# A change to a kernel

A Trainium2 kernel in Tile for eight cores. Each change is traced through the code before it is run; then its result is given, and at the end why.

## The inputs

From the reference program:

~~~python
D_MODEL = 1024
BATCH = 1
SEQ = 512
DEPTH = 2
N_META = 16
CHUNK = 128
PAD = (-N_META) % CHUNK
RET_HEADS = 4
RET_DK = 48
RET_DV = 96
RET_QK = RET_HEADS * RET_DK
RET_W = RET_HEADS * RET_DV
POOL_WINDOWS = (2, 4, 8, 16)
POOL_GROUP = 64
POOL_W = len(POOL_WINDOWS) * POOL_GROUP
FOX_HEADS = 6
FOX_DH = 64
FOX_W = FOX_HEADS * FOX_DH
D_MIX = RET_W + POOL_W + FOX_W
IN_SPLITS = (RET_QK, RET_QK, RET_W, RET_W, POOL_W, FOX_W, FOX_W, FOX_W, FOX_HEADS)
D_IN = sum(IN_SPLITS)
D_FF = -(-8 * D_MODEL // (3 * 256)) * 256
ROPE_BASE = 10000.0
LN_EPS = 1e-5
NEG_INF = -1e30
ALPHA = (2.0 * DEPTH) ** 0.25
BETA = (8.0 * DEPTH) ** -0.25
kernel_name = 'hymba_style_retention_pool_fox_deepnorm'
_drawn_inputs = setup_float32
def setup_float32(seed: int = 0) -> dict:
    key = jax.random.key(0)
    ks = jax.random.split(key, 20)
    f32 = jnp.float32
    x = jax.random.normal(ks[0], (BATCH, SEQ, D_MODEL), f32)
    meta = jax.random.normal(ks[1], (N_META, D_MODEL), f32)
    ln_emb_g = 1.0 + 0.01 * jax.random.normal(ks[2], (D_MODEL,), f32)
    ln_emb_b = 0.01 * jax.random.normal(ks[3], (D_MODEL,), f32)
    w_in = jax.random.normal(ks[4], (DEPTH, D_MODEL, D_IN), f32) * D_MODEL ** -0.5
    b_f = jax.random.uniform(ks[5], (DEPTH, FOX_HEADS), f32, 1.0, 4.0)
    ret_gn_g = 1.0 + 0.01 * jax.random.normal(ks[6], (DEPTH, RET_W), f32)
    pool_w = jax.random.normal(ks[7], (DEPTH, len(POOL_WINDOWS), POOL_GROUP, POOL_GROUP), f32) * POOL_GROUP ** -0.5
    pool_scale = 1.0 + 0.1 * jax.random.normal(ks[8], (DEPTH, POOL_W), f32)
    w_out = jax.random.normal(ks[9], (DEPTH, D_MIX, D_MODEL), f32) * (D_MIX ** -0.5) * BETA
    ln1_g = 1.0 + 0.01 * jax.random.normal(ks[10], (DEPTH, D_MODEL), f32)
    ln1_b = 0.01 * jax.random.normal(ks[11], (DEPTH, D_MODEL), f32)
    w_ffn1 = jax.random.normal(ks[12], (DEPTH, D_MODEL, D_FF), f32) * D_MODEL ** -0.5
    w_ffn3 = jax.random.normal(ks[13], (DEPTH, D_MODEL, D_FF), f32) * D_MODEL ** -0.5
    w_ffn2 = jax.random.normal(ks[14], (DEPTH, D_FF, D_MODEL), f32) * (D_FF ** -0.5) * BETA
    ln2_g = 1.0 + 0.01 * jax.random.normal(ks[15], (DEPTH, D_MODEL), f32)
    ln2_b = 0.01 * jax.random.normal(ks[16], (DEPTH, D_MODEL), f32)
    return {'x': x, 'meta': meta, 'ln_emb_g': ln_emb_g, 'ln_emb_b': ln_emb_b,
            'w_in': w_in, 'b_f': b_f, 'ret_gn_g': ret_gn_g, 'pool_w': pool_w,
            'pool_scale': pool_scale, 'w_out': w_out, 'ln1_g': ln1_g, 'ln1_b': ln1_b,
            'w_ffn1': w_ffn1, 'w_ffn3': w_ffn3, 'w_ffn2': w_ffn2,
            'ln2_g': ln2_g, 'ln2_b': ln2_b}
def setup_float32(seed=0):
    import zlib
    import numpy as np
    out = dict(_drawn_inputs(seed))
    spreads = {}
    factors = {'ln_emb_g': 5.024,
     'ln_emb_b': 5.38,
     'ret_gn_g': 8.0,
     'ln1_g': 3.896,
     'ln1_b': 3.778,
     'ln2_g': 3.724,
     'ln2_b': 3.998}
    for name, (base, spread) in spreads.items():
        noise = np.random.default_rng([zlib.crc32(name.encode()), seed]).standard_normal(out[name].shape)
        drawn = base * np.exp(spread * noise) if base else spread * noise
        out[name] = __import__('jax').numpy.asarray(drawn.astype(out[name].dtype))
    for name, factor in factors.items():
        out[name] = (out[name] * factor).astype(out[name].dtype)
    return out
def setup_inputs():
    return {k: jnp.asarray(v).astype(jnp.bfloat16) for k, v in setup_float32(0).items()}
~~~

## The kernel

This version passes the check below.

~~~python
import numpy as np
import ml_dtypes
from concourse import mybir
import concourse.bass as bass
BF = mybir.dt.bfloat16
HF = mybir.dt.float16
F32 = mybir.dt.float32
AF = mybir.ActivationFunctionType
OP = mybir.AluOpType
AX = mybir.AxisListType
D = 1024
NM = 16
L = 528
ALPHA = 4.0 ** 0.25
EPS = 1e-5
NEG = -1e30
OQR, OKR, OVR, OGR, OU, OQF, OKF, OVF, OFL = 0, 192, 384, 768, 1152, 1408, 1792, 2176, 2560
def input_shard_spec():
    S = ("core_a", "core_b", "hbm")
    return {
        "meta": (S, None),
        "w_ffn1": (None, None, S),
        "w_ffn3": (None, None, S),
        "w_ffn2": (None, S, None),
    }
def _pack(sections):
    off, o = {}, 0
    for name, a in sections:
        off[name] = (o, a.shape[-1])
        o += a.shape[-1]
    return off, o
def _consts():
    bf = ml_dtypes.bfloat16
    com = []
    com.append(("I16", np.eye(128, dtype=np.float32)))
    com.append(("aI", np.eye(128, dtype=np.float32) * ALPHA))
    com.append(("ones", np.full((128, 128), 1.0 / D, np.float32)))
    i = np.arange(128)
    cb = [("I", np.eye(128, dtype=np.float32))]
    cb.append(("cm", np.where(i[None, :] <= i[:, None], 0.0, NEG).astype(np.float32)))
    cb.append(("cmT", np.where(i[:, None] <= i[None, :], 0.0, NEG).astype(np.float32)))
    R = np.zeros((128, 128), np.float32)
    for b in (0, 64):
        for a in range(24):
            R[b + a, b + a + 24] = -1.0
            R[b + 24 + a, b + a] = 1.0
    com.append(("RT", np.ascontiguousarray(R.T)))
    inv = 10000.0 ** (-np.arange(24, dtype=np.float32) / 24)
    ang = np.arange(L, dtype=np.float32)[None, :] * inv[:, None]
    cos = np.zeros((128, L), np.float32)
    sin = np.zeros((128, L), np.float32)
    for b in (0, 24, 64, 88):
        cos[b:b + 24] = np.cos(ang)
        sin[b:b + 24] = np.sin(ang)
    com.append(("cos", cos))
    com.append(("sin", sin))
    Gm = np.zeros((128, 64), np.float32)
    Gm[0:48, 0:48] = 1.0 / 96
    Gm[64:112, 0:48] = 1.0 / 96
    com.append(("G", Gm))
    coff, cw = _pack(com)
    C = np.concatenate([a for _, a in com], 1).astype(np.float16)
    boff, bw = _pack(cb)
    CB = np.concatenate([a for _, a in cb], 1).astype(bf)
    per = []
    for r in range(8):
        s = []
        g = 1.0 - 2.0 ** (-5.0 - (r // 2))
        sc = 48.0 ** -0.5
        x = np.arange(512)[None, :].astype(np.float64)
        j = np.arange(128)[:, None].astype(np.float64)
        s.append(("DT", np.where(x >= j, g ** np.maximum(x - j, 0), 0.0) * sc))
        a = np.arange(L)[None, :].astype(np.float64)
        dm = np.where(a >= j, g ** np.maximum(a - j, 0), 0.0) * sc
        dm[16:] = 0
        s.append(("DTm", dm))
        def band(w):
            P = np.zeros((L, L))
            for t in range(L):
                lo = max(t + 1 - w, 0)
                P[t, lo:t + 1] = 1.0 / (t + 1 - lo)
                P[t, t] -= 1.0
            PT = P.T
            d = PT[16 + 128:16 + 256, 16 + 128:16 + 256]
            p = PT[16:16 + 128, 16 + 128:16 + 256]
            mp = np.zeros((128, 128)); mp[:16] = PT[0:16, 16:144]
            mm = np.zeros((128, 16)); mm[:16] = PT[0:16, 0:16]
            return d, p, mp, mm
        z = [np.zeros((128, 128))] * 3 + [np.zeros((128, 16))]
        b64 = z if r < 6 else band((8, 16)[r - 6])
        b16 = band(2 if r < 4 else 4)
        for nm, bb in (("B64", b64), ("B16", b16)):
            for q, arr in zip(("d", "p", "mp", "mm"), bb):
                s.append((nm + q, arr))
        qa = np.zeros((128, 4)); qa[:, 0:2] = 1.0; qa[:, 3] = -60000.0 if r >= 6 else 0.0
        s.append(("qa", qa))
        ca = np.zeros((128, 4)); ca[:, 2:4] = 1.0
        s.append(("ca", ca))
        poff, pw = _pack(s)
        per.append(np.concatenate([a for _, a in s], 1))
    P = np.stack(per).astype(np.float16)
    f = []
    jj, ii = np.meshgrid(i, i, indexing="ij")
    f.append(("U", np.where(jj <= ii, 1.0, 0.0)))
    f.append(("one", np.ones((128, 128))))
    f.append(("eps", np.full((128, 1), EPS)))
    e2 = np.full((128, 1), EPS); e2[112:] = 1.0
    f.append(("eps2", e2))
    ab = np.zeros((128, 1)); ab[112:] = 1.0
    f.append(("addb", ab))
    foff, fw = _pack(f)
    Fc = np.concatenate([a for _, a in f], 1).astype(np.float32)
    fp = np.zeros((8, 128, 2), np.float32); fp[6:, :, 0] = 1.0; fp[:6, :, 1] = 1.0
    return (C, coff, cw), (CB, boff, bw), (P, poff, pw), (Fc, foff, fw), fp
def kernel(tc, ins, outs):
    nc = tc.nc
    V, A, P, T, SP = nc.vector, nc.scalar, nc.gpsimd, nc.tensor, nc.sync
    ET = mybir.EngineType
    RG = [list(range(8))]
    (C, coff, cw), (CB, boff, bw), (PC, poff, pw), (FC, foff, fw), fpc = _consts()
    dC = nc.inline_tensor(C, "kc_common")
    dB = nc.inline_tensor(CB, "kc_bf16")
    dP = nc.inline_tensor(PC, "kc_percore")
    dF = nc.inline_tensor(FC, "kc_f32")
    dFp = nc.inline_tensor(fpc, "kc_ispool")
    with (
        tc.sbuf_pool(name="w", bufs=1) as wp,
        tc.sbuf_pool(name="act", bufs=1) as sp,
        tc.psum_pool(name="ps", bufs=1) as pp,
        nc.allow_non_contiguous_dma(reason="column slices"),
        nc.allow_low_precision(reason="16-bit working tiles"),
        tc.manual_schedule(engines={ET.PE, ET.Activation, ET.DVE, ET.SP}),
    ):
        def psum(tag, shape=(128, 512), dt=F32):
            n = {"pj": 4, "c0": 2, "c1": 2}[tag]
            return pp.tile(list(shape), dt, name="ps_" + tag, tag=tag, bufs=n)
        pid = SP.snap(SP.partition_id())
        xt = sp.tile([96, D], BF, name="xt")
        V.memset(xt[32:64, :], 0.0)
        xv = ins["x"][0].rearrange("(g r s) d -> g r s d", g=2, r=8)
        for gi in range(2):
            SP.dma_start(out=xt[64 * gi:64 * gi + 32, :], in_=xv[gi, bass.ds(pid, 1)].rearrange("o s d -> (o s) d"))
        cC = wp.tile([128, cw], HF, name="cC")
        cB = wp.tile([128, bw], BF, name="cB")
        cF = wp.tile([128, fw], F32, name="cF")
        cP = wp.tile([128, pw], HF, name="cP")
        ispt = wp.tile([128, 2], F32, name="ispt")
        vr = wp.tile([80, 128], BF, name="vrows")
        A.dma_start(out=cB[:], in_=dB[:, :])
        A.dma_start(out=xt[32:34, :], in_=ins["meta"][:, :])
        A.dma_start(out=cC[:, 0:128], in_=dC[:, 0:128])
        for q, nm in enumerate(("ln_emb_g", "ln_emb_b")):
            A.dma_start(out=vr[8 * q:8 * q + 8, :], in_=ins[nm].rearrange("(m p) -> m p", p=128))
        A.preload_act_table_set("natural_log_exp_and_others")
        epst = wp.tile([128, 1], F32, name="epst")
        V.memset(epst[:], EPS)
        half = SP.snap(pid % 2)
        oth = nc.s_assert_within(SP.snap(pid + 1 - 2 * half), 0, 7)
        isp = SP.snap((pid + 2) // 8)
        foxh = nc.s_assert_within(SP.snap(pid * (1 - isp) + 5 * isp), 0, 5)
        qoff = nc.s_assert_within(SP.snap(OQF + 64 * pid - isp * (OKF - OU + 64 * 4)), OU - 384, OKF - 64)
        pgrp = nc.s_assert_within(SP.snap(2 + isp * (pid - 6)), 2, 3)
        def cc(n):
            if n in boff:
                o, w = boff[n]
                return cB[:, o:o + w]
            o, w = coff[n]
            return cC[:, o:o + w]
        def cp(n):
            o, w = poff[n]
            return cP[:, o:o + w]
        def cf(n):
            o, w = foff[n]
            return cF[:, o:o + w]
        W = [{}, {}]
        def alloc_in(l):
            w = W[l]
            w["v"] = wp.tile([128, 8, 161], BF, name=f"wv{l}")
            w["t1"] = wp.tile([128, 8, 128], BF, name=f"wt1{l}")
            w["t2"] = wp.tile([128, 8, 112], BF, name=f"wt2{l}")
            w["gu"] = wp.tile([128, 8, 128], BF, name=f"wg{l}")
            P.memset(w["t2"][:, :, 48:64], 0.0)
            P.memset(w["gu"][:, :, 112:128], 0.0)
        sm = wp.tile([128, 2, 2], BF, name="sm")
        smf = wp.tile([128, 2, 2], F32, name="smf")
        pw = wp.tile([64, 2, 160], BF, name="pw")
        pF = wp.tile([64, 2, 80], HF, name="poolF")
        P.memset(sm[:], 0.0)
        def load_small():
            SP.dma_start(out=pw[:, :, 0:64], in_=ins["pool_w"][:, bass.ds(pgrp, 1)].rearrange("l o c d -> (o c) l d"))
            SP.dma_start(out=pw[:, :, 64:80], in_=ins["pool_w"][:, bass.ds(pid // 4, 1), :, bass.ds(16 * (pid % 4), 16)].rearrange("l o c d -> (o c) l d"))
            SP.dma_start(out=pw[:, :, 80:144], in_=ins["pool_scale"][:, bass.ds(64 * pgrp, 64)].unsqueeze(0).to_broadcast([64, 2, 64]))
            SP.dma_start(out=pw[:, :, 144:160], in_=ins["pool_scale"][:, bass.ds(16 * pid, 16)].unsqueeze(0).to_broadcast([64, 2, 16]))
            SP.dma_start(out=ispt[:], in_=dFp[bass.ds(pid, 1)].rearrange("o p f -> (o p) f"))
            SP.dma_start(out=sm[:, :, 0:1], in_=ins["b_f"][:, bass.ds(foxh, 1)].unsqueeze(0).to_broadcast([128, 2, 1]))
            SP.dma_start(out=sm[64:112, :, 1:2], in_=ins["ret_gn_g"][:, bass.ds(48 * pid, 48)].rearrange("l (p o) -> p l o", o=1))
        def load_in(l):
            w = W[l]
            wi = ins["w_in"][l].rearrange("(k p) c -> p k c", p=128)
            SP.dma_start(out=w["t1"][:, :, 0:64], in_=wi[:, :, bass.ds(qoff, 64)])
            SP.dma_start(out=w["t1"][:, :, 64:128], in_=wi[:, :, bass.ds(qoff + 384, 64)])
            SP.dma_start(out=w["gu"][:, :, 0:64], in_=wi[:, :, bass.ds(OU + 64 * (pid // 4), 64)])
            SP.dma_start(out=w["gu"][:, :, 64:112], in_=wi[:, :, bass.ds(OGR + 48 * pid, 48)])
        def load_in2(l):
            w = W[l]
            wi = ins["w_in"][l].rearrange("(k p) c -> p k c", p=128)
            SP.dma_start(out=w["v"][:, :, 0:64], in_=wi[:, :, bass.ds(OVF + 64 * foxh, 64)])
            SP.dma_start(out=w["v"][:, :, 64:112], in_=wi[:, :, bass.ds(OVR + 48 * oth, 48)])
            SP.dma_start(out=w["v"][:, :, 112:160], in_=wi[:, :, bass.ds(OVR + 48 * pid, 48)])
            SP.dma_start(out=w["v"][:, :, 160:161], in_=wi[:, :, bass.ds(OFL + foxh, 1)])
            if l == 0:
                load_small()
            SP.dma_start(out=w["t2"][:, :, 0:48], in_=wi[:, :, bass.ds(OQR + 48 * (pid // 2), 48)])
            SP.dma_start(out=w["t2"][:, :, 64:112], in_=wi[:, :, bass.ds(OKR + 48 * (pid // 2), 48)])
        def prep_small():
            V.tensor_copy(smf[:], sm[:])
            V.tensor_tensor(pF[:], pw[:, :, 0:80], pw[:, :, 80:160], OP.mult)
            V.tensor_scalar(pF[:, :, 0:64], pF[:, :, 0:64], ispt[0:64, 0:1], None, OP.mult)
        def prep_in(l):
            w = W[l]
            V.tensor_scalar(w["v"][:, :, 0:64], w["v"][:, :, 0:64], ispt[:, 1:2], None, OP.mult)
        def load_out(l, gate):
            w = W[l]
            wo = wp.tile([128, 8, D], BF, name=f"wo{l}")
            s = ins["w_out"][l]
            gate(wo[0:1, 0:1, 0:1])
            SP.dma_start(out=wo[0:64, 0:6, :], in_=s[640:1024, :].rearrange("(r p) d -> p r d", p=64))
            SP.dma_start(out=wo[0:64, 6:8, :], in_=s[512:640, :].rearrange("(r p) d -> p r d", p=64))
            SP.dma_start(out=wo[64:112, :, :], in_=s[0:384, :].rearrange("(r p) d -> p r d", p=48))
            SP.dma_start(out=wo[112:128, :, :], in_=s[384:512, :].rearrange("(r p) d -> p r d", p=16))
            w["o"] = wo
        def load_f13(l, gate):
            w = W[l]
            f1 = wp.tile([128, 8, 352], BF, name=f"f1{l}")
            f3 = wp.tile([128, 8, 352], BF, name=f"f3{l}")
            gate(f1[0:1, 0:1, 0:1])
            SP.dma_start(out=f1[:], in_=ins["w_ffn1"][l].rearrange("(k p) c -> p k c", p=128))
            SP.dma_start(out=f3[:], in_=ins["w_ffn3"][l].rearrange("(k p) c -> p k c", p=128))
            w["f1"], w["f3"] = f1, f3
        def load_f2(l, gate):
            w = W[l]
            f2 = wp.tile([128, 3, D], BF, name=f"f2{l}")
            gate(f2[0:1, 0:1, 0:1])
            SP.dma_start(out=f2[:, 0:2, :], in_=ins["w_ffn2"][l, 0:256, :].rearrange("(k p) c -> p k c", p=128))
            SP.dma_start(out=f2[0:96, 2, :], in_=ins["w_ffn2"][l, 256:352, :])
            w["f2"] = f2
        alloc_in(0)
        load_in(0)
        alloc_in(1)
        ST = []
        for l in range(2):
            s = {}
            s["kx"] = sp.tile([128, L], HF, name=f"kx{l}")
            s["qx"] = sp.tile([128, L], HF, name=f"qx{l}")
            s["kr"] = sp.tile([48, L], HF, name=f"kr{l}")
            s["qr"] = sp.tile([48, L], HF, name=f"qr{l}")
            s["vt"] = sp.tile([128, 5, 272], HF, name=f"vt{l}")
            s["fb"] = sp.tile([128, 5], F32, name=f"fb{l}")
            s["lf"] = sp.tile([128, 5], F32, name=f"lf{l}")
            s["ca"] = sp.tile([128, 5, 4], HF, name=f"ca{l}")
            s["qa"] = sp.tile([128, 5, 4], HF, name=f"qa{l}")
            P.memset(s["vt"][:, :, 64:128], 1.0)
            P.memset(s["vt"][:, :, 128:256].rearrange("p j (a b) -> p j a b", a=2)[:, :, :, 48:64], 0.0)
            P.memset(s["fb"][:], 1e4)
            P.memset(s["qx"][64:68, :], 1.0)
            ST.append(s)
        st = sp.tile([96, 2, 6], F32, name="bst")
        mv = sp.tile([96, 2], F32, name="bmv")
        for h in range(2):
            V.bn_stats(st[:, h, :], xt[:, 512 * h:512 * h + 512])
        V.bn_aggr(mv[:], st[:].rearrange("p a b -> p (a b)"))
        rs = sp.tile([96, 1], F32, name="rs0")
        A.activation(rs[:], mv[:, 1:2], AF.Ln, bias=epst[0:96])
        A.activation(rs[:], rs[:], AF.Exp, scale=-0.5)
        zt = sp.tile([96, D], HF, name="zt")
        V.tensor_scalar(zt[:], xt[:], mv[:, 0:1], rs[:, 0:1], OP.subtract, OP.mult)
        vec = wp.tile([128, 80], BF, name="vec")
        vp = psum("pj", (128, 16), BF)
        T.transpose(vp[:], vr[0:16, :], cc("I")[0:16, 0:16])
        A.copy(vec[:, 0:16], vp[:])
        tp = psum("pj", (128, 8, 96), HF)
        for m in range(8):
            T.transpose(tp[:, m, :], zt[:, 128 * m:128 * m + 128], cc("I16")[0:96, 0:96])
        def gb(i, n):
            return vec[:, 8 * i:8 * i + 8].unsqueeze(2).to_broadcast([128, 8, n])
        def allgather(src, n, g):
            full = sp.tile([128, 8, 8, n], HF, name="hfull", tag=f"hfull{g}", bufs=1)
            with tc.collective(replica_groups=RG, shared_outs=[full[:]], sems=1) as c:
                (rsem,) = c.sems
                inc = c.remote_dma_broadcast_einops(full[:], src[:], remote_sem=rsem, repeat="R p k f -> S p R k f")
                c.wait_inc(rsem, inc, acquire=[full[:]])
            return full
        def a2a(src, shape, tag, pat):
            dst = sp.tile(shape, HF, name="a2a_" + tag, tag="a2a_" + tag, bufs=1)
            with tc.collective(replica_groups=RG, shared_outs=[dst[:]], sems=1) as c:
                (rsem,) = c.sems
                inc = c.remote_dma_broadcast_einops(dst[:], src[:], remote_sem=rsem, rearrange=pat)
                c.wait_inc(rsem, inc, acquire=[dst[:]])
            return dst
        hown, hf = {}, {}
        for g in range(2):
            n = 34 if g == 0 else 32
            o = 0 if g == 0 else 64
            t1 = sp.tile([128, 8, n], HF, name="e1", tag="e1", bufs=2)
            h0 = sp.tile([128, 8, n], HF, name="hown", tag=f"hown{g}", bufs=3)
            V.tensor_tensor(t1[:], tp[:, :, o:o + n], gb(0, n), OP.mult)
            V.tensor_tensor(h0[:], t1[:], gb(1, n), OP.add)
            hown[g] = h0
            hf[g] = allgather(h0, n, g)
            if g == 0:
                V.tensor_copy(W[0]["v"][0:1, 0:1, 0:1], h0[0:1, 0:1, 0:1])
                load_in2(0)
                for q, nm in enumerate(("ln1_g", "ln1_b", "ln2_g", "ln2_b")):
                    A.dma_start(out=vr[16 + 16 * q:32 + 16 * q, :], in_=ins[nm].rearrange("l (m p) -> (l m) p", p=128))
                A.dma_start(out=cF[:], in_=dF[:, :])
        SP.dma_start(out=cC[:, 128:], in_=dC[:, 128:])
        SP.dma_start(out=cP[:], in_=dP[bass.ds(pid, 1)].rearrange("o p f -> (o p) f"))
        def init_masks():
            for l in range(2):
                V.tensor_copy(ST[l]["ca"][:], cp("ca").unsqueeze(1).to_broadcast([128, 5, 4]))
                V.tensor_copy(ST[l]["qa"][:], cp("qa").unsqueeze(1).to_broadcast([128, 5, 4]))
        def gate_on(t):
            def f(ap):
                V.tensor_copy(ap, t)
            return f
        def ln_a(g, X, n):
            xb = sp.tile([128, 8, 2, n], BF, name="xb", tag=f"xb{g}", bufs=1)
            A.activation(xb[:, :, 1, :], X, AF.Square)
            V.tensor_copy(xb[:, :, 0, :], X)
            return xb
        def ln_b(X, xb, n, gi, bi, out):
            stt = psum("pj", (128, 2, n))
            for m in range(8):
                T.matmul(stt[:], lhsT=cc("ones"), rhs=xb[:, m], start=(m == 0), stop=(m == 7))
            ms = sp.tile([128, n], F32, name="lms", tag="lms", bufs=2)
            V.tensor_copy(ms[:], stt[:, 0, :])
            v = sp.tile([128, n], F32, name="lv", tag="lv", bufs=2)
            V.tensor_tensor(v[:], ms[:], ms[:], OP.mult)
            V.tensor_tensor(v[:], stt[:, 1, :], v[:], OP.subtract)
            A.activation(v[:], v[:], AF.Ln, bias=epst[:])
            r = sp.tile([128, n], HF, name="lr", tag="lr", bufs=2)
            A.activation(r[:], v[:], AF.Exp, scale=-0.5)
            z = sp.tile([128, 8, n], HF, name="lz", tag="lz", bufs=2)
            V.tensor_tensor(z[:], X, ms[:].unsqueeze(1).to_broadcast([128, 8, n]), OP.subtract)
            V.tensor_tensor(z[:], z[:], r[:].unsqueeze(1).to_broadcast([128, 8, n]), OP.mult)
            V.tensor_tensor(z[:], z[:], gb(gi, n), OP.mult)
            V.tensor_tensor(out, z[:], gb(bi, n), OP.add)
        def ccols(j):
            return (0, 16) if j == 0 else (16 + 128 * (j - 1), 128)
        CY = 0.00045
        def chain(g):
            nc_ = 272 if g == 0 else 256
            c0 = 0 if g == 0 else 272
            xo = 16 if g == 0 else 0
            cols = slice(c0, c0 + nc_)
            js = [0, 1, 2] if g == 0 else [3, 4]
            pc = f"c{g}"
            for l in range(2):
                s, w = ST[l], W[l]
                H = hf[g]
                qx, kx, qa, ca, vt = s["qx"], s["kx"], s["qa"], s["ca"], s["vt"]
                hn = sp.tile([128, 8, 272], HF, name="hn", tag=f"hn{g}", bufs=1)
                for kk in range(0, 8, 4):
                    (A.copy if kk and g == 0 else V.tensor_copy)(hn[:, kk:kk + 4, xo:xo + 256].rearrange("p k (r s) -> p r k s", s=32), H[:, :, kk:kk + 4, 0:32])
                if g == 0:
                    V.tensor_copy(hn[:, :, 0:16].rearrange("p k (r s) -> p r k s", s=2), H[:, :, :, 32:34])
                if l == 0 and g == 1:
                    load_out(0, gate_on(H[0:1, 0:1, 0, 0:1]))
                    load_f13(0, gate_on(H[0:1, 0:1, 0, 0:1]))
                if l == 1 and g == 0:
                    prep_in(1)
                def proj(wt, m):
                    p = psum("pj", (128, 272))
                    for k in range(8):
                        r_ = hn[:, k, 0:nc_] if g == 0 else H[:, :, k, :]
                        T.matmul(p[0:m, 0:nc_], lhsT=wt[:, k, :], rhs=r_, start=(k == 0), stop=(k == 7))
                    return p
                p1 = proj(w["t1"], 128)
                V.tensor_copy(kx[0:64, cols], p1[64:128, 0:nc_])
                A.activation(qx[0:64, cols], p1[0:64, 0:nc_], AF.Copy, scale=0.125)
                yield 8 * 272 * CY, 0
                pg = proj(w["gu"], 128)
                uT = sp.tile([64, 272], HF, name="uT", tag=f"uT{g}", bufs=1)
                A.copy(uT[:, 0:nc_], pg[0:64, 0:nc_])
                gt = sp.tile([128, 272], F32, name="gt", tag="gt", bufs=2)
                A.activation(gt[64:128, 0:nc_], pg[64:128, 0:nc_], AF.Exp, scale=-1.0)
                V.tensor_scalar(gt[64:128, 0:nc_], gt[64:128, 0:nc_], 1e18, None, OP.min)
                A.activation(gt[64:128, 0:nc_], gt[64:128, 0:nc_], AF.Ln, bias=1.0)
                A.activation(gt[64:128, 0:nc_], gt[64:128, 0:nc_], AF.Exp, scale=-1.0)
                gate = sp.tile([128, 272], HF, name="gate", tag=f"gate{g}", bufs=1)
                if l == 0 and g == 0:
                    prep_small()
                    prep_in(0)
                V.scalar_tensor_tensor(gate[64:128, 0:nc_], pg[64:128, 0:nc_], smf[64:128, l, 1:2], gt[64:128, 0:nc_], OP.mult, OP.mult)
                yield 8 * 272 * CY, 0
                for j in js:
                    pv = psum("pj", (128, 177))
                    cj, wj = ccols(j)
                    for k in range(8):
                        T.matmul(pv[0:wj, 0:161], lhsT=hn[:, k, cj - c0:cj - c0 + wj], rhs=w["v"][:, k, :], start=(k == 0), stop=False, skip_group_check=True)
                    T.matmul(pv[0:wj, 0:64], lhsT=kx[0:64, cj:cj + wj], rhs=pF[:, l, 0:64], start=False, stop=False, skip_group_check=True)
                    T.matmul(pv[0:wj, 161:177], lhsT=uT[:, cj - c0:cj - c0 + wj], rhs=pF[:, l, 64:80], start=True, stop=True, skip_group_check=True)
                    V.tensor_scalar(s["fb"][0:wj, j:j + 1], pv[0:wj, 160:161], smf[0:wj, l, 0:1], None, OP.add)
                    V.tensor_copy(vt[0:wj, j, 0:64], pv[0:wj, 0:64])
                    A.copy(vt[0:wj, j, 128:256].rearrange("p (a b) -> p a b", a=2)[:, :, 0:48],
                           pv[0:wj, 64:160].rearrange("p (a b) -> p a b", a=2))
                    A.copy(vt[0:wj, j, 256:272], pv[0:wj, 161:177])
                j0, j1 = js[0], js[-1] + 1
                nj = j1 - j0
                fb = s["fb"]
                fa = sp.tile([128, 3], F32, name="fa", tag="fa", bufs=2)
                V.scalar_tensor_tensor(fa[:, 0:nj], fb[:, j0:j1], -1.0, fb[:, j0:j1], OP.mult, OP.max)
                A.activation(fa[:, 0:nj], fa[:, 0:nj], AF.Exp, scale=-1.0)
                A.activation(fa[:, 0:nj], fa[:, 0:nj], AF.Ln, bias=1.0)
                V.scalar_tensor_tensor(s["lf"][:, j0:j1], fb[:, j0:j1], 0.0, fa[:, 0:nj], OP.min, OP.subtract)
                yield nj * 8 * 200 * CY, 0
                p2 = proj(w["t2"], 112)
                qk = sp.tile([112, 272], HF, name="qk", tag=f"qk{g}", bufs=1)
                A.copy(qk[:, 0:nc_], p2[0:112, 0:nc_])
                yield 8 * 272 * CY, 0.3
                if l == 0 and g == 0:
                    init_masks()
                    vp2 = psum("pj", (128, 80), BF)
                    T.transpose(vp2[:], vr[:], cc("I")[0:80, 0:80])
                    A.copy(vec[:, 16:80], vp2[:, 16:80])
                cs = psum("pj", (128, 8))
                T.matmul(cs[:, j0:j1], lhsT=cf("U"), rhs=s["lf"][:, j0:j1], start=True, stop=False)
                mats = []
                for sh in range(1, 5):
                    lo, hi = max(j0, sh), j1
                    if lo < hi:
                        mats.append((lo, hi, sh))
                for q, (lo, hi, sh) in enumerate(mats):
                    T.matmul(cs[:, lo:hi], lhsT=cf("one"), rhs=s["lf"][:, lo - sh:hi - sh], start=False, stop=(q == len(mats) - 1))
                V.tensor_scalar(ca[:, j0:j1, 0], cs[:, j0:j1], -1.0, None, OP.mult)
                V.scalar_tensor_tensor(ca[:, j0:j1, 1], cs[:, j0:j1], -1.0, ca[:, j0:j1, 0], OP.mult, OP.subtract)
                pr = psum("pj", (112, 272))
                T.matmul(pr[:, 0:nc_], lhsT=cc("RT")[0:112, 0:112], rhs=qk[:, 0:nc_], start=True, stop=True)
                ra = sp.tile([112, 272], HF, name="ra", tag="ra", bufs=2)
                rb = sp.tile([112, 272], HF, name="rb", tag="rb", bufs=2)
                V.tensor_tensor(ra[:, 0:nc_], qk[:, 0:nc_], cc("cos")[0:112, cols], OP.mult)
                V.tensor_tensor(rb[:, 0:nc_], pr[:, 0:nc_], cc("sin")[0:112, cols], OP.mult)
                V.tensor_tensor(s["qr"][:, cols], ra[0:48, 0:nc_], rb[0:48, 0:nc_], OP.add)
                V.tensor_tensor(s["kr"][:, cols], ra[64:112, 0:nc_], rb[64:112, 0:nc_], OP.add)
                yield 0.3, 0.2
                cr = psum("pj", (128, 272))
                for j in js:
                    cj, wj = ccols(j)
                    T.matmul(cr[64:68, cj - c0:cj - c0 + wj], lhsT=ca[0:wj, j, :], rhs=cc("I")[0:wj, 0:wj], start=True, stop=True)
                A.copy(kx[64:68, cols], cr[64:68, 0:nc_])
                yield 0.15, 0.5
                qmeta = g == 0 and l == 0
                qjs = ([0] if qmeta else []) + ([1, 2] if g == 0 else [3, 4])
                i0 = ccols(qjs[0])[0]
                i1 = 272 if g == 0 else 528
                ni = i1 - i0
                kjs = [0, 1, 2] if g == 0 else [0, 1, 2, 3, 4]
                for j in qjs:
                    cj, wj = ccols(j)
                    end = cj + wj
                    lo = 16 if end > 512 else 0
                    S = psum("pj", (128, 512))
                    T.matmul(S[0:wj, 0:end - lo], lhsT=qx[0:66, cj:end], rhs=kx[0:66, lo:end], start=True, stop=False)
                    T.matmul(S[0:wj, cj - lo:end - lo], lhsT=cc("I")[0:wj, 0:wj], rhs=cc("cm")[0:wj, 0:wj], start=False, stop=True)
                    if lo:
                        S2 = psum("pj", (128, 16))
                        T.matmul(S2[:], lhsT=qx[0:66, cj:end], rhs=kx[0:66, 0:16], start=True, stop=True)
                        mm = sp.tile([128, 2], F32, name="mm", tag="mm", bufs=2)
                        V.tensor_reduce(mm[:, 1:2], S2[:], AX.X, OP.max)
                        V.tensor_reduce(mm[:, 0:1], S[:, 0:end - lo], AX.X, OP.max)
                        V.tensor_reduce(qa[0:wj, j, 2:3], mm[:], AX.X, OP.max, negate=True)
                    else:
                        V.tensor_reduce(qa[0:wj, j, 2:3], S[0:wj, 0:end], AX.X, OP.max, negate=True)
                of = psum(pc, (128, 272))
                orr = psum(pc, (128, 272))
                def ret_scores(j):
                    cj, wj = ccols(j)
                    lo = max(cj, i0)
                    n = i1 - lo
                    Sr = psum("pj", (128, 272))
                    T.matmul(Sr[0:wj, 0:n], lhsT=s["kr"][:, cj:cj + wj], rhs=s["qr"][:, lo:i1], start=True, stop=True)
                    rt = sp.tile([128, 272], HF, name="rt", tag=f"rt{g}", bufs=5)
                    dt = cp("DTm")[0:16, lo:i1] if j == 0 else cp("DT")[:, lo - cj:i1 - cj]
                    V.tensor_tensor(rt[0:wj, 0:n], Sr[0:wj, 0:n], dt, OP.mult)
                    return rt
                def fox_scores(j):
                    cj, wj = ccols(j)
                    lo = max(cj, i0)
                    n = i1 - lo
                    diag = cj >= i0
                    Sp = psum("pj", (128, 272))
                    T.matmul(Sp[0:wj, 0:n], lhsT=kx[0:68, cj:cj + wj], rhs=qx[0:68, lo:i1], start=True, stop=not diag)
                    if diag:
                        T.matmul(Sp[0:wj, 0:wj], lhsT=cc("I")[0:wj, 0:wj], rhs=cc("cmT")[0:wj, 0:wj], start=False, stop=True)
                    pt = sp.tile([128, 272], HF, name="pt", tag=f"pt{g}", bufs=3)
                    A.activation(pt[0:wj, 0:n], Sp[0:wj, 0:n], AF.Exp)
                    return pt
                def pv_mm(acc, c_, t, j, first):
                    cj, wj = ccols(j)
                    lo = max(cj, i0)
                    T.matmul(acc[:, lo - i0:ni], lhsT=vt[0:wj, j, c_:c_ + 128], rhs=t[0:wj, 0:i1 - lo], start=first, stop=False, skip_group_check=True)
                rts = [ret_scores(j) for j in kjs]
                yield 0.2 * len(qjs) + 0.1 * len(kjs), 0.7
                mr = psum("pj", (128, 272))
                for j in qjs:
                    cj, wj = ccols(j)
                    T.matmul(mr[64:68, cj - i0:cj - i0 + wj], lhsT=qa[0:wj, j, :], rhs=cc("I")[0:wj, 0:wj], start=True, stop=True)
                A.copy(qx[64:68, i0:i1], mr[64:68, 0:ni])
                for q, j in enumerate(kjs):
                    pv_mm(orr, 128, rts[q], j, q == 0)
                bands = []
                for j in qjs:
                    if j == 0:
                        bands.append((j, 0, 16, "mm"))
                    elif j == 1:
                        bands += [(j, 0, 16, "mp"), (j, 1, 128, "d")]
                    else:
                        bands += [(j, j - 1, 128, "p"), (j, j, 128, "d")]
                for q, (j, kj, kw, nm) in enumerate(bands):
                    cj, wj = ccols(j)
                    T.matmul(orr[96:128, cj - i0:cj - i0 + wj], lhsT=vt[0:kw, kj, 240:272], rhs=cp("B16" + nm)[0:kw, 0:wj],
                             start=False, stop=q == len(bands) - 1, skip_group_check=True)
                ob = sp.tile([128, 272], HF, name="ob", tag=f"ob{g}", bufs=1)
                os2 = sp.tile([128, 272], BF, name="os2", tag=f"os2{g}", bufs=1)
                V.tensor_copy(ob[:, 0:ni], orr[:, 0:ni])
                A.activation(os2[:, 0:ni], orr[:, 0:ni], AF.Square)
                yield 0.12 * len(kjs) + 0.35, 0
                pts = {}
                for q, j in enumerate(kjs):
                    pts[j] = fox_scores(j)
                    if q:
                        pv_mm(of, 0, pts[kjs[q - 1]], kjs[q - 1], q == 1)
                    yield 0.25, 0.3
                pv_mm(of, 0, pts[kjs[-1]], kjs[-1], False)
                for q, (j, kj, kw, nm) in enumerate(bands):
                    cj, wj = ccols(j)
                    T.matmul(of[0:64, cj - i0:cj - i0 + wj], lhsT=vt[0:kw, kj, 0:64], rhs=cp("B64" + nm)[0:kw, 0:wj],
                             start=False, stop=q == len(bands) - 1, skip_group_check=True)
                n = 34 if qmeta else 32
                src = sp.tile([128, 8, n], HF, name="osrc", tag=f"osrc{g}", bufs=1)
                xq = 16 if qmeta else 0
                me = psum("pj", (128, 272))
                e2 = psum("pj", (128, 272))
                T.matmul(me[64:128, 0:ni], lhsT=cc("G"), rhs=ob[:, 0:ni], start=True, stop=True)
                T.matmul(e2[64:128, 0:ni], lhsT=cc("G"), rhs=os2[:, 0:ni], start=True, stop=True)
                v = sp.tile([128, 272], F32, name="gv", tag="gv", bufs=2)
                ll = sp.tile([64, 272], F32, name="ll", tag="ll", bufs=2)
                hs = slice(64, 128)
                A.activation(v[hs, 0:ni], me[hs, 0:ni], AF.Square)
                V.tensor_tensor(v[hs, 0:ni], e2[hs, 0:ni], v[hs, 0:ni], OP.subtract)
                A.activation(ll[:, 0:ni], of[64:128, 0:ni], AF.Ln, bias=ispt[64:128, 0:1])
                A.activation(v[hs, 0:ni], v[hs, 0:ni], AF.Ln, bias=cf("eps2")[hs])
                rr = sp.tile([128, 272], HF, name="rr", tag="rr", bufs=2)
                A.activation(rr[hs, 0:ni], v[hs, 0:ni], AF.Exp, scale=-0.5)
                A.activation(ll[:, 0:ni], ll[:, 0:ni], AF.Exp, scale=-1.0)
                z = sp.tile([128, 272], HF, name="gz", tag="gz", bufs=2)
                V.tensor_tensor(z[hs, 0:ni], ob[hs, 0:ni], me[hs, 0:ni], OP.subtract)
                V.tensor_tensor(z[hs, 0:ni], z[hs, 0:ni], rr[hs, 0:ni], OP.mult)
                go = i0 - c0
                r32 = lambda ap: ap.rearrange("p (r s) -> p r s", s=32)
                r2 = lambda ap: ap.rearrange("p (r s) -> p r s", s=2)
                V.scalar_tensor_tensor(src[hs, :, 0:32], r32(gate[hs, go + xq:go + xq + 256]), cf("addb")[hs],
                                       r32(z[hs, xq:xq + 256]), OP.add, OP.mult)
                V.tensor_tensor(src[0:64, :, 0:32], r32(of[0:64, xq:xq + 256]), r32(ll[:, xq:xq + 256]), OP.mult)
                if qmeta:
                    V.scalar_tensor_tensor(src[hs, :, 32:34], r2(gate[hs, 0:16]), cf("addb")[hs], r2(z[hs, 0:16]), OP.add, OP.mult)
                    V.tensor_tensor(src[0:64, :, 32:34], r2(of[0:64, 0:16]), r2(ll[:, 0:16]), OP.mult)
                ot = a2a(src, [128, 8, n], f"o{g}", "R p S f -> S p R f")
                yield 0.12 + 0.1 + 0.25, 4.5
                X = psum(pc, (128, 8, n))
                T.matmul(X[:], lhsT=cc("aI"), rhs=hown[g][:, :, 0:n], start=True, stop=False, skip_group_check=True)
                for m in range(8):
                    for r in range(8):
                        T.matmul(X[:, m, :], lhsT=w["o"][:, r, 128 * m:128 * m + 128], rhs=ot[:, r, :],
                                 start=False, stop=(r == 7), skip_group_check=True)
                if l == 0 and g == 0:
                    load_f2(0, gate_on(ot[0:1, 0:1, 0:1]))
                xb = ln_a(g, X[:], n)
                yield 2.5, 0.5
                h1 = sp.tile([128, 8, n], HF, name="hown", tag=f"hown{g}", bufs=3)
                ln_b(X[:], xb, n, 2 + l, 4 + l, h1[:])
                hown[g] = h1
                h1f = allgather(h1, n, g)
                yield 0.25, 5.0
                if l == 0 and g == 0:
                    w_gate = gate_on(h1f[0:1, 0:1, 0, 0:1])
                    w_gate(W[1]["t1"][0:1, 0:1, 0:1])
                    load_in(1)
                    load_in2(1)
                if l == 0 and g == 1:
                    load_out(1, gate_on(h1f[0:1, 0:1, 0, 0:1]))
                N = 8 * n
                gT = sp.tile([128, 3, 272], BF, name="gT", tag=f"gT{g}", bufs=1)
                for t in range(3):
                    mw = 128 if t < 2 else 96
                    pa = psum("pj", (128, 272))
                    pb = psum("pj", (128, 272))
                    for wt, p in ((w["f1"], pa), (w["f3"], pb)):
                        for k in range(8):
                            T.matmul(p[0:mw, 0:N], lhsT=wt[:, k, 128 * t:128 * t + mw], rhs=h1f[:, :, k, :], start=(k == 0), stop=(k == 7))
                    e = sp.tile([128, 272], F32, name="fe", tag="fe", bufs=2)
                    A.activation(e[0:mw, 0:N], pa[0:mw, 0:N], AF.Exp, scale=-1.0)
                    V.tensor_scalar(e[0:mw, 0:N], e[0:mw, 0:N], 1e18, None, OP.min)
                    A.activation(e[0:mw, 0:N], e[0:mw, 0:N], AF.Ln, bias=1.0)
                    sg = sp.tile([128, 272], BF, name="fs", tag="fs", bufs=3)
                    A.activation(sg[0:mw, 0:N], e[0:mw, 0:N], AF.Exp, scale=-1.0)
                    V.tensor_tensor(sg[0:mw, 0:N], pa[0:mw, 0:N], sg[0:mw, 0:N], OP.mult)
                    V.tensor_tensor(gT[0:mw, t, 0:N], pb[0:mw, 0:N], sg[0:mw, 0:N], OP.mult)
                    yield 16 * 272 * CY, 0 if t < 2 else 1.5
                yp = sp.tile([128, 8, 8, n], HF, name="yp", tag=f"yp{g}", bufs=1)
                for m in range(8):
                    py = psum("pj", (128, 8, n))
                    for t in range(3):
                        mw = 128 if t < 2 else 96
                        T.matmul(py[:], lhsT=w["f2"][0:mw, t, 128 * m:128 * m + 128], rhs=gT[0:mw, t, 0:N], start=(t == 0), stop=(t == 2))
                    (A.copy if m % 2 else V.tensor_copy)(yp[:, :, m, :], py[:])
                rc = a2a(yp, [128, 8, 8, n], f"y{g}", "R p S k f -> S p R k f")
                yield 24 * 272 * CY, 3.0
                if l == 0 and g == 0:
                    load_f13(1, gate_on(rc[0:1, 0:1, 0, 0:1]))
                if l == 0 and g == 1:
                    load_f2(1, gate_on(rc[0:1, 0:1, 0, 0:1]))
                X = psum(pc, (128, 8, n))
                T.matmul(X[:], lhsT=cc("aI"), rhs=hown[g][:, :, 0:n], start=True, stop=False)
                for r in range(8):
                    T.matmul(X[:], lhsT=cc("I"), rhs=rc[:, r], start=False, stop=(r == 7))
                xb = ln_a(g, X[:], n)
                yield 9 * 272 * CY, 0.5
                h2 = sp.tile([128, 8, n], HF, name="hown", tag=f"hown{g}", bufs=3)
                ln_b(X[:], xb, n, 6 + l, 8 + l, h2[:])
                hown[g] = h2
                if l == 0:
                    hf[g] = allgather(h2, n, g)
                    yield 0.25, 5.0
            y = hown[g]
            ty = psum("pj", (32, 8, 128), HF)
            for m in range(8):
                T.transpose(ty[:, m, :], y[:, m, :], cc("I16"))
            yt = sp.tile([32, D], BF, name="yt", tag="yt", bufs=1)
            V.tensor_copy(yt[:], ty[:].rearrange("p a b -> p (a b)"))
            fin = sp.tile([32, 8, D], BF, name="fin", tag="fin", bufs=1)
            with tc.collective(replica_groups=RG, shared_outs=[fin[:]], sems=1) as c:
                (rsem,) = c.sems
                inc = c.remote_dma_broadcast_einops(fin[:], yt[:], remote_sem=rsem, repeat="R p f -> S p R f")
                c.wait_inc(rsem, inc, acquire=[fin[:]])
            SP.dma_start(out=outs[0][0, 256 * g:256 * g + 256, :].rearrange("(r s) d -> s r d", s=32), in_=fin[:])
            yield 0.5, 0
        gens = {0: chain(0), 1: chain(1)}
        ready = {0: 0.0, 1: 1.6}
        pe = 0.0
        while gens:
            i = min(gens, key=lambda q: (max(ready[q], pe), ready[q]))
            try:
                p_, l_ = next(gens[i])
            except StopIteration:
                del gens[i]
                continue
            pe = max(ready[i], pe) + p_
            ready[i] = pe + l_
~~~

## The check

Each version is built for the chip and then run in the instruction-level simulator with its race detector on. The run must end, and the outputs must be finite and agree with the reference within bounds. A version can fail by a data race, a semaphore race, a deadlock, NaN or inf, wrong values, a read of memory that it has not written, or a refusal by the build. The simulator fills memory that was never written with NaN and refuses most reads of bytes that still belong to an earlier tile. Tile gives a tile its slot at its first write; tiles of one tag take their slots in the order in which the code first writes them, while other ready work may be reordered; a deadlock over slots is found when the kernel is built. The race detector takes semaphore waits and drains, with what follows from them, as order. Queue order serves between TensorE's matmuls and transposes, except in the row-tile case below; on another engine it does not order a compute instruction's write after an earlier compute instruction's read, whatever the distance. It also counts as data races, when nothing orders them, two engines on one PSUM bank and 32-partition quadrant, reads included; two matmuls from different row tiles of one tiling mode into one bank and quadrant; and two Pool instructions in which different Q7 cores both read or both write the same 16 partitions, the cores being counted from each operand's start partition. A wait on an engine's compute instruction covers its earlier compute instructions. Most reads of SBUF or PSUM bytes last written under another tensor's name are refused, padding included.

## Change 1, to the kernel above

~~~diff
--- before.py
+++ after.py
@@ -129,7 +129,7 @@
         tc.psum_pool(name="ps", bufs=1) as pp,
         nc.allow_non_contiguous_dma(reason="column slices"),
         nc.allow_low_precision(reason="16-bit working tiles"),
-        tc.manual_schedule(engines={ET.PE, ET.Activation, ET.DVE, ET.SP}),
+        tc.manual_schedule(engines={ET.SP}),
     ):
         def psum(tag, shape=(128, 512), dt=F32):
             n = {"pj": 4, "c0": 2, "c1": 2}[tag]
@@ -649,7 +649,7 @@
         ready = {0: 0.0, 1: 1.6}
         pe = 0.0
         while gens:
-            i = min(gens, key=lambda q: (max(ready[q], pe), ready[q]))
+            i = min(gens, key=lambda q: (max(ready[q], pe), q))
             try:
                 p_, l_ = next(gens[i])
             except StopIteration:
~~~

### Trace

1. The diff has two hunks.
   - Hunk 1 cuts `tc.manual_schedule(engines={ET.PE, ET.Activation, ET.DVE, ET.SP})` to `{ET.SP}`. TensorE, ScalarE and VectorE streams become open to reordering; no buffer, shape or tag changes.
   - Hunk 2 changes the tie key from `ready[q]` to `q`. This alters the order in which the two chains emit code, and so the first-write order of tags shared by both chains.

2. Hunk 2 by hand. `pe=0`, `ready={0: 0.0, 1: 1.6}`. Chain 0 emits t1 (0.979) and gu (1.958). Both keys are then 1.958: the old key took chain 1, the new one takes chain 0. Chain 0 emits v (4.118), then t2 (5.098, ready 5.398). Chain 1 starts at 5.098.

3. Is a Python name used before its load is emitted? `load_out(0...)` and `load_f13(0...)` sit in chain 1's first step, emitted at 5.098. Chain 0 reads `w["o"]` in the step after its first a2a, which ends at 14.355 and gives ready 18.855. The names exist by then. `load_f2(0...)` is emitted by chain 0 in that same step, before either chain's FFN.

4. Middle trip. Chain 0's h1 allgather gives ready 27.1 and its FFN slices end at 32.98. Chain 1's first slice follows and emits `load_out(1...)`. Chain 0's `yp` step ends at 37.88, and its `rc` step at 42.89 emits `load_f13(1...)`. Chain 1's `rc` step at 49.23 emits `load_f2(1...)`. Chain 0 enters layer 1 at 51.48, so all layer 1 weights are emitted before use. Chain 1 enters layer 1 at about 56.6, after `prep_in(1)`.

5. Does chain 1 read chain 0's keys before they are written? In layer 0, chain 0 emits RoPE at 6.08 and the `kx[64:68, cols]` copy at 7.36, while chain 1's score step comes at 12.985. `lf` from chain 0 (step ending at 4.118) precedes chain 1's shifted sums. `prep_small`, `init_masks` and `vec[:, 16:80]` all precede chain 1's uses. Layer 1 opens with the same offsets: chain 0 finishes t2 at about 56.6, then chain 1 starts. This closes on the emission order.

6. Can the new interleave exhaust a shared tag? `pj` has 4 slots, and every `pj` tile is last read before the yield of the step that made it. Tags shared by the chains (`gt`, `fa`, `ra`, `rb`, `mm`, `lms`, `lv`, `lr`, `lz`, `gv`, `ll`, `rr`, `gz`, `fe`, `fs`, `yt`, `fin`) are step-local too. `rt{g}`, `pt{g}`, `hown{g}` and `c{g}` belong to one chain. Every slot reuse therefore waits only on earlier code.

7. Hunk 1: does free ordering make a slot cycle? First writes within a tag keep code order, and each release depends on earlier instructions, so the wait graph points backward in code. SP, still in code order, fits the same direction. All cores run one program, so collective order agrees across cores.

8. Free ordering of accumulation. `cs`, `S`, `Sp`, `of`, `orr` and `X` each open with a `start=True` matmul whose columns cover the later ones. For example, `pv_mm` at key block 0 writes `i0:i1` entirely. Overlapping writes keep that opener first.

9. The delicate group is `pv`: eight matmuls and the `pF` one write columns 0:161, while `rhs=pF[:, l, 64:80], start=True` writes 161:177 of the same bank. The Trainium skill's PSUM page says such a start clears the written bits of the whole bank on the written quadrants. Between k=0 and the `kx` matmul it would make a partial sum be overwritten. Before k=0 it would be harmless, because data survives a clear. Does the tracker let it move? Same-bank accesses within one tensor are tracked, and a TensorE pair is given queue order, so the later one stays behind. Code priority also puts it last. How the scheduler represents that order is not printed, so a residual risk stays.

10. Row tiles: every `lhsT` starts at partition 0, so no reordering pairs different row tiles in one bank. The 4+2+2 PSUM slots fill eight banks without sharing. ScalarE and VectorE reads of one bank, such as `orr` into `ob` and `os2`, are separated by tracked dependencies.

11. Gates such as `gate_on(H[0:1, 0:1, 0, 0:1])` write the weight tile before its DMA overwrites it, so freeing VectorE keeps that pair ordered by overlap. All ScalarE functions stay within the preloaded set or its fillers.

12. Weighing: nothing certain was found. The riskiest access is the second `start=True` in `pv`, closed by the same-bank TensorE order. A pass is the forecast, with wrong values the main alternative.

Verdict before the run: it passes the check (chance of passing: 70 in 100).

### Result

The version passed the check.

## Why change 1 passed

A near version read memory that it had not written, or went out of bounds:

~~~text
concourse.bass_interp.WorkerFailure: Worker process crashed during simulation: 1 (exit code 1), 2 (exit code 1), 3 (exit code 1), 4 (exit code 1), 5 (exit code 1), 6 (exit code 1), 7 (exit code 1), 8 (exit code 1)
Worker 1 raised RuntimeError: Attempt to read data for sbuf tensor ca0_261 (id: 33) accessed memory that's partially uninitialized
(The other workers' errors are in this exception's `raised`, and on stderr.)
~~~

From that version to this one:

~~~diff
--- before.py
+++ after.py
@@ -130,5 +130,5 @@
         nc.allow_non_contiguous_dma(reason="column slices"),
         nc.allow_low_precision(reason="16-bit working tiles"),
-        tc.manual_schedule(engines={ET.PE, ET.Activation, ET.DVE, ET.SP}),
+        tc.manual_schedule(engines={ET.SP}),
     ):
         def psum(tag, shape=(128, 512), dt=F32):
@@ -650,5 +650,5 @@
         pe = 0.0
         while gens:
-            i = min(gens, key=lambda q: (max(ready[q], pe), 1-q))
+            i = min(gens, key=lambda q: (max(ready[q], pe), q))
             try:
                 p_, l_ = next(gens[i])
~~~

The easiest break is emission order across the chains. `init_masks()` stands in chain 0's RoPE step, yet fills `ca` for both chains: `V.tensor_copy(ST[l]["ca"][:], ...)` is the only writer of columns 2:4. Each chain's `cr` matmul reads `lhsT=ca[0:wj, j, :]`, all four columns.

With `q` as tie key, chain 0 emits t1, gu, v and t2 by 5.098, chain 1 one projection, then chain 0 `init_masks()` at 6.077. Chain 1's `cr` step comes only at 12.335.

With `1-q`, chain 1 wins at 1.958 and emits t1, gu, v and t2 to 6.336. Chain 0 emits v (8.496), chain 1 RoPE (8.796, ready 8.996), chain 0 t2 (9.775, ready 10.075). Chain 1's `cr` step follows at 9.775, before `init_masks()`. Columns 2:4 are still unwritten, which fits the message: `ca0_261`, "partially uninitialized".

The rule is the check's: bytes never written hold NaN and a matmul's read of them is refused. The first changed line likely plays no part, since no dependency can place a write emitted later before the read; that split was not run. The original key `ready[q]` alternated the chains and kept chain 0 ahead.

On a chip. No chip run of this version is shown, and a pass in the simulator leaves that open.

The trace in hindsight. The forecast was right. Step 5 decided it: "`prep_small`, `init_masks` and `vec[:, 16:80]` all precede chain 1's uses". It did not single out columns 2:4 of `ca`, the bytes the near version lacked.

The emission times recount correctly, among them 5.098, 14.355, 27.105, 32.980, 42.895, 49.231 and 51.481. 

Step 9's doubt about the second `start=True` in `pv` is settled for this build in the simulator only; how the scheduler orders that TensorE pair rested on unprinted builder behaviour. Step 7's slot-cycle doubt is settled by the build. Step 11's claim about the table set rests partly on a guess, since `Square` is not named in the Trainium skill's list of fillers.

To carry over. When a change reorders the emission of interleaved generators, replay the picker by hand and check that every one-time initialisation inside one generator is emitted before the other generator's first read of all its bytes.
